# A change to a kernel

A Trainium2 kernel in raw Bass. Each change is traced through the code before it is run; then its result is given, and at the end why.

## The inputs

From the reference program:

~~~python
D_MODEL = 1024
BATCH = 1
SEQ = 1024
DEPTH = 1
N_META = 16
EPS = 1e-6
MLA_HEADS = 8
MLA_NOPE = 64
MLA_ROPE = 32
MLA_V = 64
Q_LORA = 384
KV_LORA = 256
ROPE_BASE = 10000.0
Q_BLOCK = 128
MLA_WIDTH = MLA_HEADS * MLA_V
HG_HEADS = 4
HG_DK = 128
HG_DV = 128
HG_CHUNK = 64
HG_FWIDTH = HG_HEADS * HG_DK
HG_WIDTH = HG_HEADS * HG_DV
N_GROUPS = 8
EXPERTS_PER_GROUP = 8
N_EXPERTS = N_GROUPS * EXPERTS_PER_GROUP
TOP_K = 2
D_EXPERT = 256
MOE_BLOCK = 128
IN_SIZES = (Q_LORA, KV_LORA, MLA_ROPE, HG_FWIDTH, HG_FWIDTH, HG_WIDTH, HG_WIDTH, D_MODEL, D_MODEL)
D_IN = sum(IN_SIZES)
kernel_name = 'hybrid_mla_hgrn2_hiermoe_block'
_drawn_inputs = setup_inputs
def setup_inputs(seed: int = 0) -> dict:
    key = jax.random.key(seed)
    ks = jax.random.split(key, 24)
    f32 = jnp.float32
    def nrm(k, shape, scale):
        return jax.random.normal(k, shape, f32) * scale
    def gain(k, shape):
        return 1.0 + 0.02 * jax.random.normal(k, shape, f32)
    return {
        'x': nrm(ks[0], (BATCH, SEQ, D_MODEL), 1.0),
        'meta_tokens': nrm(ks[1], (N_META, D_MODEL), 1.0),
        'attn_norm': gain(ks[2], (DEPTH, D_MODEL)),
        'w_in': nrm(ks[3], (DEPTH, D_MODEL, D_IN), D_MODEL ** -0.5),
        'q_norm': gain(ks[4], (DEPTH, Q_LORA)),
        'w_uq': nrm(ks[5], (DEPTH, Q_LORA, MLA_HEADS * (MLA_NOPE + MLA_ROPE)), Q_LORA ** -0.5),
        'kv_norm': gain(ks[6], (DEPTH, KV_LORA)),
        'w_ukv': nrm(ks[7], (DEPTH, KV_LORA, MLA_HEADS * (MLA_NOPE + MLA_V)), KV_LORA ** -0.5),
        'lb_table': nrm(ks[8], (DEPTH + 1, HG_FWIDTH), 0.5),
        'hg_norm': gain(ks[9], (DEPTH, HG_WIDTH)),
        'w_br_mla': nrm(ks[10], (DEPTH, MLA_WIDTH, D_MODEL), MLA_WIDTH ** -0.5),
        'w_br_hgrn': nrm(ks[11], (DEPTH, HG_WIDTH, D_MODEL), HG_WIDTH ** -0.5),
        'b_gate': nrm(ks[12], (DEPTH, 2, D_MODEL), 0.02),
        'w_out': nrm(ks[13], (DEPTH, D_MODEL, D_MODEL), D_MODEL ** -0.5),
        'ffn_norm': gain(ks[14], (DEPTH, D_MODEL)),
        'w_group': nrm(ks[15], (DEPTH, D_MODEL, N_GROUPS), D_MODEL ** -0.5),
        'b_group': nrm(ks[16], (DEPTH, N_GROUPS), 0.01),
        'w_route': nrm(ks[17], (DEPTH, D_MODEL, N_EXPERTS), D_MODEL ** -0.5),
        'b_route': nrm(ks[18], (DEPTH, N_EXPERTS), 0.01),
        'w1': nrm(ks[19], (DEPTH, N_EXPERTS, D_MODEL, D_EXPERT), D_MODEL ** -0.5),
        'w3': nrm(ks[20], (DEPTH, N_EXPERTS, D_MODEL, D_EXPERT), D_MODEL ** -0.5),
        'w2': nrm(ks[21], (DEPTH, N_EXPERTS, D_EXPERT, D_MODEL), D_EXPERT ** -0.5),
        'final_norm': gain(ks[22], (D_MODEL,)),
    }
def setup_inputs(seed=0):
    import zlib
    import numpy as np
    out = dict(_drawn_inputs(seed))
    spreads = {}
    factors = {'attn_norm': 3.287,
     'q_norm': 8.0,
     'kv_norm': 8.0,
     'hg_norm': 15.547,
     'b_gate': 6.649,
     'b_group': 36.88,
     'b_route': 39.944,
     'final_norm': 7.975,
     'ffn_norm': 8.0,
     'w_group': 2.729,
     'w_route': 2.915,
     'w1': 2.715}
    for name, (base, spread) in spreads.items():
        noise = np.random.default_rng([zlib.crc32(name.encode()), seed]).standard_normal(out[name].shape)
        drawn = base * np.exp(spread * noise) if base else spread * noise
        out[name] = __import__('jax').numpy.asarray(drawn.astype(out[name].dtype))
    for name, factor in factors.items():
        out[name] = (out[name] * factor).astype(out[name].dtype)
    return out
~~~

## The kernel

This version passes the check below. Parts that the changes do not touch are left out, as marked.

~~~python
from contextlib import ExitStack
import numpy as np
import concourse.bass as bass
from concourse import mybir
F32 = mybir.dt.float32
F32R = mybir.dt.float32r
I32 = mybir.dt.int32
U32 = mybir.dt.uint32
ACT = mybir.ActivationFunctionType
ALU = mybir.AluOpType
AX = mybir.AxisListType
P = 128
D = 1024
DK = D // P
SEQ = 1024
TT = SEQ // P
# ... lines 17 to 32 left out
GROUPS, PER_GROUP, EXPERTS, DE = 8, 8, 64, 256
ROWS = 4
SLOTS = 1024
CAP = 64
NBUF = 7
XB = 3
PAIRS = EXPERTS // 2
AHEAD = 3
LEAST = -3.0e38
SKIP = 4096.0
THIRDS = [(0, 352), (352, 352), (704, NT - 704)]
SWAP = [(i + ROPE // 2) % ROPE for i in range(ROPE)]
class Steps:
    def __init__(self, eng, sem):
        self.eng, self.sem, self.base, self.k = eng, sem, 0, 0
    def mark(self, ins):
        ins.then_inc(self.sem, 1)
        self.k += 1
    def link(self, ins):
        self.mark(ins)
        self.eng.wait_ge(self.sem, self.base + self.k)
    def now(self):
        return self.base + self.k
    def enter(self, i, per):
        self.outer, self.per = self.base + self.k, per
        self.base, self.k = self.outer + i * per, 0
    def leave(self, n):
        assert self.k == self.per, (self.k, self.per)
        self.base, self.k = self.outer + n * self.per, 0
class Ctx:
    def __init__(self, a, out):
        self.x, self.meta_tokens, self.attn_norm, self.w_in = a["x"], a["meta_tokens"], a["attn_norm"], a["w_in"]
        self.q_norm, self.w_uq, self.kv_norm, self.w_ukv = a["q_norm"], a["w_uq"], a["kv_norm"], a["w_ukv"]
        self.lb_table, self.hg_norm, self.b_gate = a["lb_table"], a["hg_norm"], a["b_gate"]
        self.w_br_mla, self.w_br_hgrn, self.w_out = a["w_br_mla"], a["w_br_hgrn"], a["w_out"]
        self.ffn_norm, self.w_group, self.b_group = a["ffn_norm"], a["w_group"], a["b_group"]
        self.w_route, self.b_route, self.final_norm = a["w_route"], a["b_route"], a["final_norm"]
# ... lines 70 to 72 left out
def semaphores(nc, phase):
    made = []
    def clear():
        nc.clear_and_free_semaphores(made)
        nc.all_engine_barrier()
    phase.callback(clear)
    def sem(name):
        made.append(nc.alloc_semaphore(name=name))
        return made[-1]
    return sem
# ... lines 83 to 87 left out
def mm3(pe, out, lh, ll, rh, rl, start, stop):
    pe.matmul(out, lh, rh, start=start, stop=False)
    pe.matmul(out, lh, rl, start=False, stop=False)
    return pe.matmul(out, ll, rh, start=False, stop=stop)
def phase_project(nc, g):
    NCH = SEQ // CH
    NB = 2 * DK
    with ExitStack() as ph:
        sb = lambda n, s, d=F32: ph.enter_context(nc.sbuf_tensor(n, s, d))
        sem = semaphores(nc, ph)
        w = [sb(f"h_w{b}", [P, DK, P]) for b in range(2)]
        wh = [sb(f"h_wh{b}", [P, DK, P], F32R) for b in range(2)]
        wl = [sb(f"h_wl{b}", [P, DK, P], F32R) for b in range(2)]
# ... lines 101 to 121 left out
        right = lambda n, sh: g.qkv.enter_context(nc.sbuf_tensor(n, sh, F32, side="right"))
# ... lines 123 to 127 left out
        square, gain = d1[:, 0:SEQ], gt[0][:, :]
# ... lines 129 to 132 left out
        x_in = [sem(f"h_x_in{b}") for b in range(4)]
        gain_in, meta_in, cst_in, bias_in = sem("h_gain_in"), sem("h_meta_in"), sem("h_cst_in"), sem("h_bias_in")
        sum_ok, root_ok, u_ok, u_tr, uh_ok, ul_ok = (sem("h_sum_ok"), sem("h_root_ok"), sem("h_u_ok"), sem("h_u_tr"),
                                                     sem("h_uh_ok"), sem("h_ul_ok"))
        consts, cst, lb_ok, dv = sem("h_consts"), sem("h_cst"), sem("h_lb_ok"), sem("h_dv")
        w_in = [sem(f"h_w_in{b}") for b in range(2)]
        wh_ok, wl_ok, mm = sem("h_wh_ok"), sem("h_wl_ok"), sem("h_mm")
        sig_f, f_ok, lf_ok, b_ok, vt_ok, sig_q, q_ok, sig_g, g_ok = (
            sem("h_sig_f"), sem("h_f_ok"), sem("h_lf_ok"), sem("h_b_ok"), sem("h_vt_ok"), sem("h_sig_q"), sem("h_q_ok"),
            sem("h_sig_g"), sem("h_g_ok"))
        e_ok, m_ok, vtr, v_ok, ktr, kdn_ok, s0_mm, s0_ok = (
            sem("h_e_ok"), sem("h_m_ok"), sem("h_vtr"), sem("h_v_ok"), sem("h_ktr"), sem("h_kdn_ok"), sem("h_s0_mm"),
            sem("h_s0_ok"))
# ... lines 146 to 156 left out
        block = ph.enter_context(nc.Block())
        w_src = g.w_in[0].rearrange("(p j) n -> p j n", j=DK)
# ... lines 159 to 162 left out
        bank = lambda i, a=0, n=512, rows=P: g.ps[0:rows, i * 512 + a:i * 512 + a + n]
# ... lines 164 to 177 left out
        ORDER = [0, TT, 1, 2, 3, 4, 5, 6, 7]
        place = lambda t: (META, 0) if t == TT else (P, META + t * P)
# ... lines 180 to 200 left out
            def load_x(n):
                rows, col = place(ORDER[n])
                if rows == META:
                    sp.dma_start(x[xbuf(n)][0:META, :], g.meta_tokens).then_inc(x_in[xbuf(n)], 16)
                else:
                    sp.dma_start(x[xbuf(n)], g.x[0, col - META:col - META + P, :]).then_inc(x_in[xbuf(n)], 16)
            def load_w(J):
                kind, r = JOBS[J]
                flat = w[J % 2][:, :, :].rearrange("p j n -> p (j n)")
                if kind == "p":
                    sp.dma_start(w[J % 2][:, :, 0:ROPE], w_src[:, :, C_KPE:C_KPE + ROPE]).then_inc(w_in[J % 2], 16)
                elif kind in COL:
                    sp.dma_start(w[J % 2][:, :, :], w_src[:, :, COL[kind] + r * P:COL[kind] + (r + 1) * P]).then_inc(w_in[J % 2], 16)
                elif kind in "VK":
                    part = kv_src[:, :, :, NOPE:P] if kind == "V" else kv_src[:, :, :, 0:NOPE]
                    for j in range(2):
                        sp.dma_start(flat[:, j * 512:(j + 1) * 512].rearrange("p (h c) -> p h c", h=HEADS),
                                     part[:, j, :, :]).then_inc(w_in[J % 2], 16)
                else:
                    part = q_src[:, :, :, NOPE:QH] if kind == "R" else q_src[:, :, 4 * r:4 * r + 4, 0:NOPE]
                    size = HEADS * ROPE
                    for j in range(3):
                        sp.dma_start(flat[:, j * size:(j + 1) * size].rearrange("p (h c) -> p h c", h=part.shape[2]),
                                     part[:, j, :, :]).then_inc(w_in[J % 2], 16)
# ... lines 225 to 452 left out
        def _(dve):
# ... lines 454 to 470 left out
            def low(J):
                dve.wait_ge(wh_ok, J + 1)
                dve.tensor_tensor(used(wl, J), used(w, J), used(wh, J).bitcast(F32), ALU.subtract).then_inc(wl_ok, 1)
# ... lines 474 to 576 left out
            def rotated_q(n):
# ... lines 578 to 590 left out
                ins = dve.tensor_tensor(rope_q[r][:, cols], rope_q[r][:, cols], turned_q[:, cols], ALU.add)
# ... lines 592 to 866 left out
def phase_attention(nc, g):
    with ExitStack() as ph:
        sb = lambda n, s, d=F32: ph.enter_context(nc.sbuf_tensor(n, s, d))
        sem = semaphores(nc, ph)
# ... lines 871 to 873 left out
        rest_p, rest_T = sb("t_rest_p", [P, NT]), sb("t_rest_T", [P, TT + 1, P])
# ... lines 875 to 879 left out
        pa_ok, pb_ok, pc_ok = sem("t_pa_ok"), sem("t_pb_ok"), sem("t_pc_ok")
# ... lines 881 to 891 stand in the diff
        groups = lambda i: [list(range(a, min(a + 4, i + 1))) for a in range(0, i + 1, 4)]
        steps = [(n, i) for n in range(PAIRS) for i in range(TT)]
        g_before = [sum(len(groups(i)) for _, i in steps[:k]) for k in range(len(steps) + 1)]
# ... lines 895 to 898 left out
        turned = lambda k, n, m: g.ps[:, (T_BANK + k) * 512:(T_BANK + k) * 512 + n * P].rearrange(
# ... lines 900 to 906 left out
        br = [a[0].rearrange("(j p) n -> p j n", p=P) for a in (g.w_br_mla, g.w_br_hgrn)]
        @block.sync
        def _(sp):
            def load_w(f):
                src = br[1][:, :, FILL[f] * P:(FILL[f] + 1) * P] if f < DK else br[0][:, :, (f - DK) * P:(f - DK + 1) * P]
                sp.dma_start(g.br_w[f % 2][:, :, :], src).then_inc(w_in[f % 2], 16)
# ... lines 913 to 918 left out
            for h in range(HEADS):
# ... lines 920 to 925 stand in the diff
                if f < DK - 2:
                    sp.wait_ge(f_ok, 2 * f + 2)
                    sp.dma_start(g.gates[D + FILL[f] * P:D + (FILL[f] + 1) * P, :], g.br_gate[f % 2][:, 1, :]).then_inc(stored[f % 2], 16)
# ... lines 929 to 931 left out
            for b in range(2):
# ... lines 933 to 938 stand in the diff
            def expo(k, b):
# ... lines 940 to 949 left out
            def high(k):
                n, i = steps[k]
                c, m = out_cols(i)
                act.wait_ge(o_mm, k // 2 + 1)
                act.activation(g.omTh[:, n, c:c + m], g.ps[:, O_BANK * 512:O_BANK * 512 + m], ACT.Copy).then_inc(oh_ok, 1)
# ... lines 955 to 963 left out
            for k, (n, i) in enumerate(steps):
                if k and i % 2 == 0 and k != BREAK + 1:
                    high(k - 1)
                for gi in range(len(groups(i))):
                    copy(k, 0, gi, pa_ok)
# ... lines 969 to 974 stand in the diff
                    act.wait_ge(p_tr[REST], 1)
                    act.activation(rest_T[:, 0:4, :], turned(0, 4, P), ACT.Copy).then_inc(pr_ok, 1)
# ... lines 977 to 1011 left out
            def low(k):
                n, i = steps[k]
                c0, m = out_cols(i)
                dve.wait_ge(oh_ok, k // 2 + 1)
                dve.tensor_tensor(g.omTl[:, n, c0:c0 + m], g.ps[:, O_BANK * 512:O_BANK * 512 + m],
                                  g.omTh[:, n, c0:c0 + m].bitcast(F32), ALU.subtract).then_inc(ol_ok, 1)
# ... lines 1018 to 1178 left out
def expert_loaders(g):
    up = [a[0].rearrange("e (p j) f -> p e j f", j=DK) for a in (g.w1, g.w3)]
    down = g.w2[0].rearrange("e (j p) n -> p e j n", j=2)
    def load_up(eng, e, b):
        for r in range(2):
            eng.dma_start(g.r13[b][:, r, :, :], up[r][:, bass.ds(e, 1), :, :].rearrange("p a j f -> p (a j) f")
                          ).then_inc(g.w_up_in[b], 16)
    def load_down(eng, e, b):
# ... lines 1187 to 1303 stand in the diff
                                   sb("f_not8", [P, 8]), sb("f_sel", [P, 8, 8]))
        ex8, sc, warm = sb("f_ex8", [P, 8]), sb("f_sc", [P, 16]), sb("f_warm", [P, 1])
        V = [sb(f"f_V{b}", [P, 2, 3, EXPERTS]) for b in range(2)]
        Ms = [sb(f"f_Ms{b}", [P, EXPERTS]) for b in range(2)]
        Pm = sb("f_Pm", [P, 2, P])
# ... lines 1309 to 1320 stand in the diff
            sem("f_rt_ok"), sem("f_u_ok"))
        h_tr, hT_ok, lg_mm, lg_ok, eg_ok, d_ok, ed_ok, M_ok, ga_ok, Vt_ok, Vg_ok = (
            sem("f_h_tr"), sem("f_hT_ok"), sem("f_lg_mm"), sem("f_lg_ok"), sem("f_eg_ok"), sem("f_d_ok"), sem("f_ed_ok"),
            sem("f_M_ok"), sem("f_ga_ok"), sem("f_Vt_ok"), sem("f_Vg_ok"))
        rk_mm, P_ok, oh_mm, cum_ok, slot_ok, rows_ok, warm_ok, dv, rec_out = (
            sem("f_rk_mm"), sem("f_P_ok"), sem("f_oh_mm"), sem("f_cum_ok"), sem("f_slot_ok"), sem("f_rows_ok"),
# ... lines 1327 to 1340 stand in the diff
                sp.wait_ge(h_ok, 2 * t + 2)
                sp.dma_start(g.h[t * P:(t + 1) * P, :], x[t % 2][:, :]).then_inc(h_out[t % 2], 16)
# ... lines 1343 to 1351 stand in the diff
            sp.dma_start(wr[:, :, GROUPS:R], g.w_route[0].rearrange("(j p) n -> p j n", p=P)).then_inc(cst_in, 16)
# ... lines 1353 to 1366 stand in the diff
                    sp.wait_ge(h_tr, 2 * t + 2)
# ... lines 1368 to 1391 stand in the diff
                      allow_small_or_imprecise_dtypes=True).then_inc(cst, 1)
            pool.iota(tok[:, :], pattern=[[P, TT]], base=-int(SKIP), channel_multiplier=1,
                      allow_small_or_imprecise_dtypes=True).then_inc(cst, 1)
# ... lines 1395 to 1398 left out
            pool.wait_ge(rec_z, 1)
            pool.iota(g.rec[:, :, :, 0], pattern=[[2 * P, TT], [1, 2]], base=0, channel_multiplier=2,
                      allow_small_or_imprecise_dtypes=True).then_inc(rec_z, 1)
# ... lines 1402 to 1410 stand in the diff
                settle(pool, g)
                for c in range(2):
                    pool.indirect_dma_start(out=g.table, out_offset=bass.IndirectOffsetOnAxis(ap=g.slot[:, t, c:c + 1], axis=0),
# ... lines 1414 to 1419 stand in the diff
            settle(pool, g)
            for i in range(XB - 1):
                pool.indirect_dma_start(out=xr[i], out_offset=None, in_=g.u2,
                                        in_offset=bass.IndirectOffsetOnAxis(ap=g.src[:, i:i + 1], axis=0),
                                        bounds_check=SEQ - 1, oob_is_err=False).then_inc(xr_in[i], 16)
# ... lines 1425 to 1436 stand in the diff
                act.wait_ge(ss_ok, 2 * t + 2)
                act.wait_ge(s0_ok, t + 1)
                act.activation(st[:, 3:4], st[:, 1:2], ACT.Sqrt, scale=1.0 / D, bias=st[:, 2:3]).then_inc(rt_ok, 1)
            def turned(t, q):
# ... lines 1441 to 1444 left out
            def table(t, func, n):
                if 2 * t + n:
                    act.wait_ge(warm_ok, 2 * t + n)
                act.activation(warm[:, :], g.eps[:, :], func).then_inc(warm_ok, 1)
# ... lines 1449 to 1453 left out
            def valued(t):
                one = V[t % 2]
# ... lines 1456 to 1458 left out
                for k in range(2):
                    act.activation(one[:, k, 0, :], one[:, k, 2, :], ACT.Copy, scale=tok[:, t:t + 1]).then_inc(Vt_ok, 1)
                act.wait_ge(ga_ok, t + 1)
                for k in range(2):
# ... lines 1463 to 1468 stand in the diff
                    turned(t, 0)
                square(t, 1)
                root(t)
                if t < TT - 1:
                    turned(t, 0)
# ... lines 1474 to 1489 stand in the diff
                dve.wait_ge(w_mm, 2 * t + q + 1)
                cols = slice(q * 512, (q + 1) * 512)
                dve.tensor_tensor(x[t % 2][:, cols], x[t % 2][:, cols], bank(2 * (t % 2) + q), ALU.add).then_inc(h_ok, 1)
            def first_sum(t):
                dve.wait_ge(ss_ok, 2 * t + 1)
                if t:
                    dve.wait_ge(rt_ok, t)
                dve.tensor_scalar(st[:, 2:3], st[:, 0:1], 1.0 / D, EPS, ALU.mult, ALU.add).then_inc(s0_ok, 1)
# ... lines 1498 to 1539 left out
            def place(t):
                M = V[t % 2]
                dve.wait_ge(rk_mm, t + 1)
                for k in range(2):
                    ins = dve.scalar_tensor_tensor(out=tmp[:, :], in0=M[:, k, 2, :], scalar=1.0, in1=RK, op0=ALU.mult,
                                                   op1=ALU.mult, accum_out=rank[:, k:k + 1])
                    c.link(ins)
                if t:
                    dve.wait_ge(oh_mm, t)
                for k in range(2):
                    dve.tensor_scalar(Pm[:, k, :], io128[:, :, :].rearrange("p a s -> p (a s)"), rank[:, k:k + 1], None,
                                      ALU.is_equal).then_inc(P_ok, 1)
                dve.tensor_tensor(Mcum[:, :], Mcum[:, :], Ms[t % 2][:, :], ALU.add).then_inc(cum_ok, 1)
# ... lines 1553 to 1559 stand in the diff
            for j in range(DK):
# ... lines 1561 to 1568 stand in the diff
                scaled(t)
# ... lines 1570 to 1589 left out
        def tensor(pe):
# ... lines 1591 to 1596 stand in the diff
                for j in range(4 * (n % 2), 4 * (n % 2) + 4):
                    last = mm3(pe, bank(2 * b + q), mh[b][:, j, :], ml[b][:, j, :], g.woh[:, j, q * 512:(q + 1) * 512],
# ... lines 1599 to 1601 left out
            def turn(t, q):
# ... lines 1603 to 1605 left out
                for j in range(4):
                    last = pe.transpose(bank(4 + q, j * P, P), x[t % 2][:, (4 * q + j) * P:(4 * q + j + 1) * P], g.ident[:, :])
# ... lines 1608 to 1659 left out
def experts_part(nc, g, sem):
    HALF = DE // 2
    LATE = (SLOTS // CAP - 1) * EXPERTS
    with ExitStack() as here:
        sb = lambda n, s, d=F32: here.enter_context(nc.sbuf_tensor(n, s, d))
# ... lines 1665 to 1671 stand in the diff
        y_out = [sem(f"m_y_out{b}") for b in range(XB)]
        x_tr, xT_ok, up_mm, sig_ok, prod_ok, hid_ok = (sem("m_x_tr"), sem("m_xT_ok"), sem("m_up_mm"), sem("m_sig_ok"),
                                                       sem("m_prod_ok"), sem("m_hid_ok"))
        h_tr, hT_ok, dn_mm, y_ok = sem("m_h_tr"), sem("m_hT_ok"), sem("m_dn_mm"), sem("m_y_ok")
# ... lines 1676 to 1688 left out
        gain, square = g.r2[1][:, 0, :], g.r2[1][:, 1, :]
        pair = [wide(3 + t // 2)[:, t % 2 * 2 * D:t % 2 * 2 * D + 2 * D].rearrange("p (c d) -> p c d", c=2) for t in range(TT)]
        h_in, gain_in, stored = sem("z_h_in"), sem("z_gain_in"), sem("z_stored")
        pair_in = [sem(f"z_pair_in{t}") for t in range(TT)]
        first_ok, sum_ok, ss_ok, rt_ok, rc_ok, o_ok = (sem("z_first_ok"), sem("z_sum_ok"), sem("z_ss_ok"), sem("z_rt_ok"),
                                                       sem("z_rc_ok"), sem("z_o_ok"))
        y_src = g.y.rearrange("(t c) d -> t c d", c=2)
        bank = lambda i, a=0, n=512, r0=0, r1=P: g.ps[r0:r1, i * 512 + a:i * 512 + a + n]
        late_bank = lambda i, a=0, n=512, rows=P: g.ps[0:rows, i * 512 + a:i * 512 + a + n]
        turned = lambda i, n: late_bank(i, 0, n * CAP).rearrange("p (j t) -> p j t", j=n)
# ... lines 1699 to 1785 left out
        def scalar(act):
# ... lines 1787 to 1794 left out
            for e in range(EXPERTS + 1):
# ... lines 1796 to 1800 left out
                if e >= 1:
# ... lines 1802 to 1807 stand in the diff
                                       bank(Y_BANK + (e + 1) % 2, 0, 512, CAP * q, CAP * (q + 1)), ACT.Copy,
                                       scale=g.gate[CAP * q:CAP * (q + 1), e - 1:e]).then_inc(y_ok, 1)
            def late(k, e, c):
# ... lines 1811 to 1922 left out
def phase_experts(nc, g):
# ... lines 1924 to 1933 stand in the diff
        def _(pool):
            first[1](pool)
# ... lines 1936 to 1941 stand in the diff
        def _(dve):
            first[3](dve)
# ... lines 1944 to 1955 stand in the diff
    g.table = nc.dram_tensor("slots", [EXPERTS * SLOTS, ROWS], F32, kind="Internal").ap()
    with ExitStack() as keep:
        g.most = keep.enter_context(nc.sbuf_tensor("most", [P, 1], I32))
        g.ident = keep.enter_context(nc.sbuf_tensor("ident", [P, P], F32))
# ... lines 1960 to 1965 left out
        g.ps = keep.enter_context(nc.psum_tensor("ps", [P, 8 * 512], F32))
        left = lambda st, n, sh, d=F32: st.enter_context(nc.sbuf_tensor(n, sh, d))
# ... lines 1968 to 1970 left out
        g.uTh = g.uT.enter_context(nc.sbuf_tensor("uTh", [P, DK, NT], F32R, side="right"))
        g.uTl = g.uT.enter_context(nc.sbuf_tensor("uTl", [P, DK, NT], F32R, side="right"))
        with ExitStack() as g.qkv:
# ... lines 1974 to 1977 left out
            g.br_w = [left(ring, f"br_w{b}", [P, 4, P]) for b in range(2)]
            g.br_wh = [left(ring, f"br_wh{b}", [P, 4, P], F32R) for b in range(2)]
# ... lines 1980 to 2022 stand in the diff
# ... lines 2023 to 2042 left out
~~~

## The check

Each version is built for the chip and then run in the instruction-level simulator with its race detector on. The run must end, and the outputs must be finite and agree with the reference within bounds. A version can fail by a data race, a semaphore race, a deadlock, NaN or inf, wrong values, a read of memory that it has not written, or a refusal by the build. The simulator fills memory that was never written with NaN and refuses most reads of bytes that still belong to an earlier tile. The race detector takes semaphore waits and drains, with what follows from them, as order. Queue order serves between TensorE's matmuls and transposes, except in the row-tile case below; on another engine it does not order a compute instruction's write after an earlier compute instruction's read, whatever the distance. It also counts as data races, when nothing orders them, two engines on one PSUM bank and 32-partition quadrant, reads included; two matmuls from different row tiles of one tiling mode into one bank and quadrant; and two Pool instructions in which different Q7 cores both read or both write the same 16 partitions, the cores being counted from each operand's start partition. A wait on an engine's compute instruction covers its earlier compute instructions. Most reads of SBUF or PSUM bytes last written under another tensor's name are refused, padding included.

## Change 1, to the kernel above

~~~diff
--- before.py
+++ after.py
@@ -881,11 +881,13 @@
         pr_ok, o_mm, oh_ok, ol_ok, dv = sem("t_pr_ok"), sem("t_o_mm"), sem("t_oh_ok"), sem("t_ol_ok"), sem("t_dv")
         ro_mm, rh_ok, rl_ok = sem("t_ro_mm"), sem("t_rh_ok"), sem("t_rl_ok")
         w_in, gate_in, stored = ([sem(f"t_{n}{b}") for b in range(2)] for n in ("w_in", "gate_in", "stored"))
+        table_ok, table_out = sem("t_table_ok"), sem("t_table_out")
         m_gate_in, wh_ok, wl_ok, f_mm, f_ok = sem("t_m_gate_in"), sem("t_wh_ok"), sem("t_wl_ok"), sem("t_f_mm"), sem("t_f_ok")
         block = ph.enter_context(nc.Block())
         PAIRS, REST = HEADS // 2, 2
         S_BANK, T_BANK, O_BANK, R_BANK, RO_BANK, F_BANK = (0, 2), 4, 6, 0, 3, 7
         BREAK = TT - 1
+        TABLE_PARTS = EXPERTS * SLOTS * ROWS // P // SLOTS
         FILL = list(range(2, DK)) + [0, 1]
         rows = lambda i: P - META if i == 0 else P
         qcol = lambda i: 0 if i == 0 else P * i - META
@@ -920,6 +922,10 @@
                 sp.dma_start(mask_r[h * META:(h + 1) * META, :], g.mask[0:META, 0:META]).then_inc(mask_in, 16)
             for n in range(2):
                 sp.dma_start(g.br_gate[n][:, 0, :], g.gates[n * P:(n + 1) * P, :]).then_inc(m_gate_in, 16)
+            sp.wait_ge(table_ok, 1)
+            for n in range(TABLE_PARTS):
+                sp.dma_start(g.table.rearrange("(p s) r -> p (s r)", p=P)[:, n * SLOTS:(n + 1) * SLOTS],
+                             rest_p[:, 0:SLOTS]).then_inc(table_out, 16)
             for f in range(DK):
                 sp.wait_ge(wl_ok, f + 1)
                 load_w(f + 2)
@@ -933,6 +939,7 @@
                 sp.wait_ge(w_in[b], 16 * (DK // 2 + 1))
         @block.gpsimd
         def _(pool):
+            pool.memset(rest_p[:, 0:SLOTS], SKIP).then_inc(table_ok, 1)
             pool.memset(rest_q[:, :, :], 0.0).then_inc(zeroed, 1)
         @block.scalar
         def _(act):
@@ -969,6 +976,7 @@
                 copy(k, 1, 0, pb_ok)
                 if k == BREAK:
                     act.wait_ge(mx_ok[REST], 1)
+                    act.wait_ge(table_out, 16 * TABLE_PARTS)
                     act.activation(rest_p[:, :], rest_score(0, NT), ACT.Exp, bias=negmax[:, REST:REST + 1],
                                    accum_out=total[:, REST:REST + 1]).then_inc(exp_ok[REST], 1)
                     high(k)
@@ -1187,117 +1195,105 @@
         eng.dma_start(g.r2[b][:, :, :], down[:, bass.ds(e, 1), :, :].rearrange("p a j n -> p (a j) n")
                       ).then_inc(g.w_down_in[b], 16)
     return load_up, load_down
-def phase_merge(nc, g):
-    with ExitStack() as ph:
-        sb = lambda n, s, d=F32: ph.enter_context(nc.sbuf_tensor(n, s, d))
-        sem = semaphores(nc, ph)
-        w, wh, wl = g.br_w, g.br_wh, g.br_wl
-        gate = g.br_gate + [sb(f"e_gate{b}", [P, 2, SEQ]) for b in range(2, 4)]
-        m = [sb(f"e_m{b}", [P, SEQ]) for b in range(2)]
-        wo = [sb(f"e_wo{b}", [P, 2, D]) for b in range(2)]
-        wo_in = [sem(f"e_wo_in{b}") for b in range(2)]
-        woh_ok, wol_ok = sem("e_woh_ok"), sem("e_wol_ok")
-        w_in = [sem(f"e_w_in{b}") for b in range(2)]
-        gate_in = [sem(f"e_gate_in{b}") for b in range(4)]
-        stored = [sem(f"e_stored{b}") for b in range(2)]
-        wh_ok, wl_ok, mm_ok, m_ok, dv = sem("e_wh_ok"), sem("e_wl_ok"), sem("e_mm_ok"), sem("e_m_ok"), sem("e_dv")
-        block = ph.enter_context(nc.Block())
-        bank = lambda i: g.ps[:, i * 512:(i + 1) * 512]
-        w_src = g.w_br_mla[0].rearrange("(j p) n -> p j n", p=P)
-        wo_src = g.w_out[0].rearrange("(j p) n -> p j n", p=P)
-        @block.sync
-        def _(sp):
-            def load_w(n):
-                if n >= 3:
-                    sp.wait_ge(wl_ok, n - 2)
-                sp.dma_start(w[n % 2][:, :, :], w_src[:, :, n * P:(n + 1) * P]).then_inc(w_in[n % 2], 16)
-            def load_gates(n):
-                if n >= 4:
-                    sp.wait_ge(m_ok, n - 3)
-                for r in range(2):
-                    sp.dma_start(gate[n % 4][:, r, :], g.gates[n * P + r * D:(n + 1) * P + r * D, :]).then_inc(gate_in[n % 4], 16)
-            def store(n):
-                sp.wait_ge(m_ok, n + 1)
-                sp.dma_start(g.merged[n * P:(n + 1) * P, :], m[n % 2][:, :]).then_inc(stored[n % 2], 16)
-            def load_out(n):
-                if n >= 2:
-                    sp.wait_ge(wol_ok, n - 1)
-                sp.dma_start(wo[n % 2][:, :, :], wo_src[:, 2 * n:2 * n + 2, :]).then_inc(wo_in[n % 2], 16)
-            load_w(2)
-            load_gates(2)
-            load_out(0)
-            load_w(3)
-            load_gates(3)
-            load_out(1)
-            for n in range(DK):
-                store(n)
-                if n + 4 < DK:
-                    load_w(n + 4)
-                    load_gates(n + 4)
-                if n in (1, 2):
-                    load_out(n + 1)
-            for b in range(2):
-                sp.wait_ge(stored[b], 16 * (DK // 2))
-        @block.scalar
-        def _(act):
-            def high(n):
-                if n >= 2:
-                    act.wait_ge(mm_ok, 2 * (n - 1))
-                    act.wait_ge(w_in[n % 2], 16 * ((n - 2) // 2) + 16)
-                act.activation(wh[n % 2][:, :, :], w[n % 2][:, :, :], ACT.Copy).then_inc(wh_ok, 1)
-            def high_out(n):
-                act.wait_ge(wo_in[n % 2], 16 * (n // 2) + 16)
-                act.activation(g.woh[:, 2 * n:2 * n + 2, :], wo[n % 2][:, :, :], ACT.Copy).then_inc(woh_ok, 1)
-            high(1)
-            for n in range(2, DK):
-                high(n)
-                if n < 6:
-                    high_out(n - 2)
-        @block.vector
-        def _(dve):
-            c = Steps(dve, dv)
-            def low(n):
-                dve.wait_ge(wh_ok, n)
-                dve.tensor_tensor(wl[n % 2][:, :, :], w[n % 2][:, :, :], wh[n % 2][:, :, :].bitcast(F32),
-                                  ALU.subtract).then_inc(wl_ok, 1)
-            low(1)
-            for n in range(DK):
-                if n >= 2:
-                    dve.wait_ge(gate_in[n % 4], 32 * ((n - 2) // 4) + 32)
-                    dve.wait_ge(stored[n % 2], 16 * (n // 2))
-                for q in range(2):
-                    dve.wait_ge(mm_ok, 2 * n + q + 1)
-                    cols = slice(q * 512, (q + 1) * 512)
-                    c.mark(dve.tensor_tensor(m[n % 2][:, cols], gate[n % 4][:, 0, cols], bank(2 * (n % 4) + q), ALU.mult))
-                if n + 2 < DK:
-                    low(n + 2)
-                dve.wait_ge(dv, c.now())
-                dve.tensor_tensor(m[n % 2][:, :], m[n % 2][:, :], gate[n % 4][:, 1, :], ALU.add).then_inc(m_ok, 1)
-                if n < 4:
-                    dve.wait_ge(woh_ok, n + 1)
-                    dve.tensor_tensor(g.wol[:, 2 * n:2 * n + 2, :], wo[n % 2][:, :, :],
-                                      g.woh[:, 2 * n:2 * n + 2, :].bitcast(F32), ALU.subtract).then_inc(wol_ok, 1)
-        @block.tensor
-        def _(pe):
-            for n in range(DK):
-                if n:
-                    pe.wait_ge(wl_ok, n)
-                if n >= 4:
-                    pe.wait_ge(m_ok, n - 3)
-                for q in range(2):
-                    cols = slice(q * 512, (q + 1) * 512)
-                    for j in range(4):
-                        last = mm3(pe, bank(2 * (n % 4) + q), wh[n % 2][:, j, :], wl[n % 2][:, j, :],
-                                   g.omTh[:, j, cols], g.omTl[:, j, cols], j == 0, j == 3)
-                    last.then_inc(mm_ok, 1)
+def merge_part(nc, g, sem):
+    w, wh, wl, wo, M = g.br_w, g.br_wh, g.br_wl, g.wo_raw, g.M
+    wo_in = [sem(f"e_wo_in{b}") for b in range(2)]
+    woh_ok, wol_ok = sem("e_woh_ok"), sem("e_wol_ok")
+    w_in = [sem(f"e_w_in{b}") for b in range(2)]
+    gate_in = [sem(f"e_gate_in{n}") for n in range(DK)]
+    wh_ok, wl_ok, mm_ok, g_ok, m_ok = sem("e_wh_ok"), sem("e_wl_ok"), sem("e_mm_ok"), sem("e_g_ok"), sem("e_m_ok")
+    g.m_ok, g.wol_ok, g.mm_ok = m_ok, wol_ok, mm_ok
+    bank = lambda i: g.ps[:, i * 512:(i + 1) * 512]
+    w_src = g.w_br_mla[0].rearrange("(j p) n -> p j n", p=P)
+    wo_src = g.w_out[0].rearrange("(j p) n -> p j n", p=P)
+    other = [g.br_gate[n][:, 1, :] for n in range(2)]
+    gate = [g.br_gate[0][:, 0, :], g.br_gate[1][:, 0, :], g.h_tile[0][:, :], g.h_tile[1][:, :],
+            g.br_gate[0][:, 0, :], g.br_gate[1][:, 0, :], other[0], other[1]]
+    ORDER = [(n, q) for n in range(DK - 2) for q in range(2)] + [(n, q) for q in range(2) for n in (DK - 2, DK - 1)]
+    done = lambda n, q: ORDER.index((n, q)) + 1
+    def sync(sp):
+        def load_w(n):
+            if n >= 3:
+                sp.wait_ge(wl_ok, n - 2)
+            sp.dma_start(w[n % 2][:, :, :], w_src[:, :, n * P:(n + 1) * P]).then_inc(w_in[n % 2], 16)
+        def load_gates(n):
+            if n >= 4:
+                sp.wait_ge(m_ok, done(n - 4, 1) if n < 6 else done(n - 6, 1))
+            sp.dma_start(gate[n], g.gates[n * P:(n + 1) * P, :]).then_inc(gate_in[n], 16)
+            for q in range(2):
+                sp.dma_start(M[q][:, n, :], g.gates[D + n * P:D + (n + 1) * P, q * 512:(q + 1) * 512]).then_inc(gate_in[n], 16)
+        def load_out(n):
+            if n >= 2:
+                sp.wait_ge(wol_ok, n - 1)
+            sp.dma_start(wo[n % 2][:, :, :], wo_src[:, 2 * n:2 * n + 2, :]).then_inc(wo_in[n % 2], 16)
+        load_w(2)
+        load_out(0)
+        load_gates(2)
+        load_w(3)
+        load_gates(3)
+        load_out(1)
+        load_gates(4)
+        load_w(4)
+        load_gates(6)
+        load_out(2)
+        load_gates(5)
+        load_w(5)
+        load_gates(7)
+        load_out(3)
+        load_w(6)
+        load_w(7)
+    def scalar(act):
+        def high(n):
+            if n >= 2:
+                act.wait_ge(mm_ok, done(n - 2, 1))
+                act.wait_ge(w_in[n % 2], 16 * ((n - 2) // 2) + 16)
+            act.activation(wh[n % 2][:, :, :], w[n % 2][:, :, :], ACT.Copy).then_inc(wh_ok, 1)
+        def high_out(n):
+            act.wait_ge(wo_in[n % 2], 16 * (n // 2) + 16)
+            act.activation(g.woh[:, 2 * n:2 * n + 2, :], wo[n % 2][:, :, :], ACT.Copy).then_inc(woh_ok, 1)
+        high(1)
+        for n in range(2, DK):
+            high(n)
+            if n < 6:
+                high_out(n - 2)
+    def tensor(pe):
+        for n, q in ORDER:
+            if n:
+                pe.wait_ge(wl_ok, n)
+            if n >= 4:
+                pe.wait_ge(m_ok, done(n - 4, q))
+            cols = slice(q * 512, (q + 1) * 512)
+            for j in range(4):
+                last = mm3(pe, bank(2 * (n % 4) + q), wh[n % 2][:, j, :], wl[n % 2][:, j, :], g.omTh[:, j, cols],
+                           g.omTl[:, j, cols], j == 0, j == 3)
+            last.then_inc(mm_ok, 1)
+    def merge_piece(dve, n, q):
+        cols = slice(q * 512, (q + 1) * 512)
+        one = gate[n][:, cols]
+        if n >= 2:
+            dve.wait_ge(gate_in[n], 48)
+        dve.wait_ge(mm_ok, done(n, q))
+        dve.tensor_tensor(one, one, bank(2 * (n % 4) + q), ALU.mult).then_inc(g_ok, 1)
+        dve.wait_ge(g_ok, done(n, q))
+        dve.tensor_tensor(M[q][:, n, :], one, other[n][:, cols] if n < 2 else M[q][:, n, :], ALU.add).then_inc(m_ok, 1)
+    def merge_split(dve, n):
+        for m in ((1, 2) if n == 0 else (n + 2,)):
+            dve.wait_ge(wh_ok, m)
+            dve.tensor_tensor(wl[m % 2][:, :, :], w[m % 2][:, :, :], wh[m % 2][:, :, :].bitcast(F32), ALU.subtract).then_inc(wl_ok, 1)
+        if n < 4:
+            dve.wait_ge(woh_ok, n + 1)
+            dve.tensor_tensor(g.wol[:, 2 * n:2 * n + 2, :], wo[n % 2][:, :, :], g.woh[:, 2 * n:2 * n + 2, :].bitcast(F32),
+                              ALU.subtract).then_inc(wol_ok, 1)
+    g.merge_piece, g.merge_split = merge_piece, merge_split
+    return sync, scalar, tensor
 def output_part(nc, g, sem):
     with ExitStack() as here:
-        m, mh, ml, x = g.m, g.mh, g.ml, g.h_tile
+        mh, ml, x = g.mh, g.ml, g.h_tile
+        merged = lambda t: g.M[t // 4][:, :, t % 4 * P:t % 4 * P + P]
         sb = lambda n, s, d=F32: here.enter_context(nc.sbuf_tensor(n, s, d))
         gain, hT = g.norm_gain, g.hT
         u, junk = sb("f_u", [P, D]), sb("f_junk", [P, 512])
         R = GROUPS + EXPERTS
-        FILLS = EXPERTS * SLOTS * ROWS // P // SLOTS
         wr, br, gT = sb("f_wr", [P, DK, R]), sb("f_br", [P, R]), sb("f_gT", [P, DK])
         st = sb("f_stat", [P, 4])
         lg, top, idx, not8, sel = (sb("f_lg", [P, R]), sb("f_top", [P, 2, 8]), sb("f_idx", [P, 2, 8], U32),
@@ -1309,12 +1305,10 @@
         Mcum, tmp, rank = sb("f_Mcum", [P, EXPERTS]), sb("f_tmp", [P, EXPERTS]), sb("f_rank", [P, 2])
         io8, io128, tok, upper = sb("f_io8", [P, 8]), sb("f_io128", [P, 2, EXPERTS]), sb("f_tok", [P, TT]), sb("f_upper", [P, P])
         srcf = sb("f_srcf", [P, PAIRS])
-        fill, xr, xr_in = g.fill, g.xrow, g.x_in
-        cst_in, cst, z_ok, rec_z, fill_ok, filled = (sem("f_cst_in"), sem("f_cst"), sem("f_z_ok"), sem("f_rec_z"),
-                                                     sem("f_fill_ok"), sem("f_filled"))
-        m_in = [sem(f"f_m_in{b}") for b in range(2)]
+        xr, xr_in = g.xrow, g.x_in
+        cst_in, cst, z_ok, rec_z = sem("f_cst_in"), sem("f_cst"), sem("f_z_ok"), sem("f_rec_z")
         x_in = [sem(f"f_x_in{b}") for b in range(2)]
-        h_out = [sem(f"f_h_out{b}") for b in range(2)]
+        h_out = g.h_out = [sem(f"f_h_out{b}") for b in range(2)]
         u_out = sem("f_u_out")
         mh_ok, ml_ok, wr_ok, w_mm, h_ok, ss_ok, s0_ok, rt_ok, u_ok = (
             sem("f_mh_ok"), sem("f_ml_ok"), sem("f_wr_ok"), sem("f_w_mm"), sem("f_h_ok"), sem("f_ss_ok"), sem("f_s0_ok"),
@@ -1327,14 +1321,9 @@
             sem("f_warm_ok"), sem("f_dv"), sem("f_rec_out"))
         g.rec_out, g.most_ok = rec_out, sem("f_most_ok")
         bank = lambda i, a=0, n=512: g.ps[:, i * 512 + a:i * 512 + a + n]
-        m_src = g.merged.rearrange("(j p) t -> p j t", p=P)
         LG = lambda t: bank(6 if t < TT - 1 else 0, 0, R)
         RK, LISTS = bank(6, P, EXPERTS), lambda a, n: bank(7, a, n)
         def sync(sp):
-            def load_m(t):
-                if t >= 2:
-                    sp.wait_ge(ml_ok, t - 1)
-                sp.dma_start(m[t % 2][:, :, :], m_src[:, :, t * P:(t + 1) * P]).then_inc(m_in[t % 2], 16)
             def load_x(t):
                 sp.dma_start(x[t % 2][:, :], g.x[0, t * P:(t + 1) * P, :]).then_inc(x_in[t % 2], 16)
             def store_h(t):
@@ -1343,9 +1332,6 @@
             def store_u(t):
                 sp.wait_ge(u_ok, t + 1)
                 sp.dma_start(g.u2[t * P:(t + 1) * P, :], u[:, :]).then_inc(u_out, 16)
-            for t in range(2):
-                load_m(t)
-                load_x(t)
             with nc.allow_non_contiguous_dma(reason="a small gain turned once"):
                 sp.dma_start(gT[:, :], g.ffn_norm[0].rearrange("(j p) -> p j", p=P)).then_inc(cst_in, 16)
             sp.dma_start(wr[:, :, 0:GROUPS], g.w_group[0].rearrange("(j p) n -> p j n", p=P)).then_inc(cst_in, 16)
@@ -1353,14 +1339,15 @@
             sp.dma_start(br[:, 0:GROUPS], g.b_group[0:1, :].to_broadcast([P, GROUPS])).then_inc(cst_in, 16)
             sp.dma_start(br[:, GROUPS:R], g.b_route[0:1, :].to_broadcast([P, EXPERTS])).then_inc(cst_in, 16)
             sp.dma_start(gain[:, :], g.ffn_norm[0:1, :].to_broadcast([P, D])).then_inc(cst_in, 16)
-            sp.wait_ge(fill_ok, 1)
-            for n in range(FILLS):
-                sp.dma_start(g.table.rearrange("(p s) r -> p (s r)", p=P)[:, n * SLOTS:(n + 1) * SLOTS],
-                             fill[:, :]).then_inc(filled, 16)
-            load_m(2)
+            sp.wait_ge(g.m_ok, 8)
+            load_x(0)
+            load_x(1)
+            sp.wait_ge(g.mm_ok, 2 * DK)
+            sp.wait_ge(g.m_ok, 2 * DK)
+            g.load_up(sp, 0, 0)
+            g.load_down(sp, 0, 0)
+            g.load_up(sp, 1, 1)
             for t in range(TT - 1):
-                if t + 3 < TT:
-                    load_m(t + 3)
                 store_h(t)
                 store_u(t)
                 if t + 2 < TT:
@@ -1368,24 +1355,24 @@
                     sp.wait_ge(h_out[t % 2], 16 * (t // 2 + 1))
                     load_x(t + 2)
                 if t == 0:
-                    for b in range(AHEAD):
-                        g.load_up(sp, b, b)
-                        g.load_down(sp, b, b)
+                    g.load_down(sp, 1, 1)
+                    g.load_down(sp, 2, 2)
+                elif t == 1:
+                    sp.wait_ge(ml_ok, 4)
+                    g.load_up(sp, 2, 2)
+                elif t == 5:
+                    sp.wait_ge(ml_ok, TT)
+                    g.load_up(sp, 3, 3)
             sp.wait_ge(w_mm, 2 * TT)
-            g.load_up(sp, AHEAD, AHEAD)
+            g.load_down(sp, 3, 3)
             store_u(TT - 1)
-            g.load_down(sp, AHEAD, AHEAD)
+            g.load_up(sp, 4, 4)
             store_h(TT - 1)
-            for b in range(AHEAD + 1, NBUF):
+            g.load_down(sp, 4, 4)
+            for b in range(5, NBUF):
                 g.load_up(sp, b, b)
-                if b == NBUF - 1:
-                    sp.wait_ge(u_out, 16 * TT)
-                    sp.wait_ge(h_tr, 2 * TT)
-                    for c in range(2):
-                        sp.wait_ge(h_out[c], 16 * (TT // 2))
                 g.load_down(sp, b, b)
         def gpsimd(pool):
-            pool.memset(fill[:, :], SKIP).then_inc(fill_ok, 1)
             pool.iota(io8[:, :], pattern=[[1, 8]], base=0, channel_multiplier=0,
                       allow_small_or_imprecise_dtypes=True).then_inc(cst, 1)
             pool.iota(io128[:, :, :], pattern=[[0, 2], [1, EXPERTS]], base=0, channel_multiplier=0,
@@ -1402,9 +1389,8 @@
             pool.iota(g.rec[:, :, :, 2], pattern=[[P, TT], [0, 2]], base=0, channel_multiplier=1,
                       allow_small_or_imprecise_dtypes=True).then_inc(rec_z, 1)
             pool.wait_ge(rec_z, 3)
-            pool.wait_ge(filled, 16 * FILLS)
-            for i in range(XB - 1):
-                pool.memset(xr[i], 0.0).then_inc(z_ok, 1)
+            pool.wait_ge(g.m_ok, 2 * DK)
+            pool.memset(xr[0], 0.0).then_inc(z_ok, 1)
             def record(t):
                 pool.wait_ge(slot_ok, t + 1)
                 pool.wait_ge(ga_ok, t + 1)
@@ -1414,6 +1400,8 @@
                                             in_=g.rec[:, t, c, :], in_offset=None).then_inc(rec_out, 16)
             for t in range(TT - 1):
                 record(t)
+            pool.wait_ge(u_ok, TT)
+            pool.memset(xr[1], 0.0).then_inc(z_ok, 1)
             pool.wait_ge(z_ok, XB - 1)
             pool.wait_ge(rows_ok, 2)
             pool.wait_ge(u_out, 16 * TT)
@@ -1425,12 +1413,16 @@
             record(TT - 1)
         def scalar(act):
             def split(t):
-                act.wait_ge(m_in[t % 2], 16 * (t // 2) + 16)
+                if t == 0:
+                    act.wait_ge(g.wol_ok, DK // 2)
+                act.wait_ge(g.m_ok, 14 if t < 4 else 16)
                 if t >= 2:
                     act.wait_ge(w_mm, 2 * (t - 2) + 2)
-                act.activation(mh[t % 2][:, :, :], m[t % 2][:, :, :], ACT.Copy).then_inc(mh_ok, 1)
+                act.activation(mh[t % 2][:, :, :], merged(t), ACT.Copy).then_inc(mh_ok, 1)
             def square(t, q):
                 act.wait_ge(h_ok, 2 * t + q + 1)
+                if q:
+                    act.wait_ge(ss_ok, 2 * t + 1)
                 act.activation(junk[:, :], x[t % 2][:, q * 512:(q + 1) * 512], ACT.Square,
                                accum_out=st[:, q:q + 1]).then_inc(ss_ok, 1)
             def root(t):
@@ -1463,6 +1455,7 @@
                     act.activation(one[:, k, 1, :], one[:, k, 2, :], ACT.Copy, scale=g.rec[:, t, k, 1:2]).then_inc(Vg_ok, 1)
             split(0)
             split(1)
+            table(0, ACT.Sqrt, 0)
             for t in range(TT):
                 square(t, 0)
                 if t == TT - 1:
@@ -1474,16 +1467,15 @@
                 turned(t, 1)
                 if t + 2 < TT:
                     split(t + 2)
-                table(t, ACT.Exp, 0)
+                table(t, ACT.Exp, 1)
                 shares(t)
                 valued(t)
-                table(t, ACT.Sqrt, 1)
+                table(t, ACT.Sqrt, 2)
         def vector(dve):
             c = Steps(dve, dv)
             def low(t):
                 dve.wait_ge(mh_ok, t + 1)
-                dve.tensor_tensor(ml[t % 2][:, :, :], m[t % 2][:, :, :], mh[t % 2][:, :, :].bitcast(F32),
-                                  ALU.subtract).then_inc(ml_ok, 1)
+                dve.tensor_tensor(ml[t % 2][:, :, :], merged(t), mh[t % 2][:, :, :].bitcast(F32), ALU.subtract).then_inc(ml_ok, 1)
             def add(t, q):
                 if q == 0:
                     dve.wait_ge(x_in[t % 2], 16 * (t // 2) + 16)
@@ -1553,7 +1545,15 @@
             def slots(t):
                 dve.scalar_tensor_tensor(out=g.slot[:, t, :], in0=sc[:, 4:6], scalar=float(SLOTS), in1=rank[:, :], op0=ALU.mult,
                                          op1=ALU.add).then_inc(slot_ok, 1)
+            for n in range(DK - 2):
+                g.merge_piece(dve, n, 0)
+                g.merge_piece(dve, n, 1)
+                g.merge_split(dve, n)
+            g.merge_piece(dve, DK - 2, 0)
+            g.merge_piece(dve, DK - 1, 0)
             low(0)
+            g.merge_piece(dve, DK - 2, 1)
+            g.merge_piece(dve, DK - 1, 1)
             low(1)
             dve.wait_ge(cst_in, 96)
             dve.wait_ge(cst, 5)
@@ -1561,8 +1561,11 @@
                 dve.tensor_scalar(wr[:, j, :], wr[:, j, :], gT[:, j:j + 1], None, ALU.mult).then_inc(wr_ok, 1)
             for t in range(TT):
                 add(t, 0)
-                first_sum(t)
+                if t < TT - 1:
+                    first_sum(t)
                 add(t, 1)
+                if t == TT - 1:
+                    first_sum(t)
                 if t:
                     place(t - 1)
                     slots(t - 1)
@@ -1591,6 +1594,8 @@
             def quarter(t, n):
                 b, q = t % 2, n // 2
                 if n == 0:
+                    if t == 0:
+                        pe.wait_ge(g.wol_ok, DK // 2)
                     pe.wait_ge(ml_ok, t + 1)
                 if n % 2 == 0 and t >= 2:
                     pe.wait_ge(h_ok, 2 * (t - 2) + q + 1)
@@ -1665,7 +1670,7 @@
         x, x_in = g.xrow, g.x_in
         xT = [sb(f"m_xT{b}", [P, DK, P]) for b in range(2)]
         sig = [sb(f"m_sig{b}", [P, HALF]) for b in range(2)]
-        y = [g.y_first] + [sb(f"m_y{b}", [P, D]) for b in range(1, XB)]
+        y = g.y_first + [sb(f"m_y{b}", [P, D]) for b in range(2, XB)]
         prod, hid = sb("m_prod", [P, HALF]), sb("m_hid", [P, HALF])
         hT = sb("m_hT", [P, 2, CAP])
         x_zero = sem("m_x_zero")
@@ -1802,6 +1807,8 @@
                     i, k = (e - 1) // 2, (e - 1) % 2
                     if k == 0 and i >= XB:
                         act.wait_ge(y_out[i % XB], 16 * (i // XB))
+                    elif k == 0 and i < 2:
+                        act.wait_ge(g.h_out[i], 16 * (TT // 2))
                     act.wait_ge(dn_mm, e)
                     for q in range(2):
                         act.activation(y[i % XB][CAP * k:CAP * (k + 1), q * 512:(q + 1) * 512],
@@ -1924,10 +1931,11 @@
     with ExitStack() as ph:
         sem = semaphores(nc, ph)
         g.x_in = [sem(f"x_rows_in{b}") for b in range(XB)]
-        first, then = output_part(nc, g, sem), experts_part(nc, g, sem)
+        merge, first, then = merge_part(nc, g, sem), output_part(nc, g, sem), experts_part(nc, g, sem)
         block = ph.enter_context(nc.Block())
         @block.sync
         def _(sp):
+            merge[0](sp)
             first[0](sp)
             then[0](sp)
         @block.gpsimd
@@ -1936,6 +1944,7 @@
             then[1](pool)
         @block.scalar
         def _(act):
+            merge[1](act)
             first[2](act)
             then[2](act)
         @block.vector
@@ -1944,12 +1953,12 @@
             then[3](dve)
         @block.tensor
         def _(pe):
+            merge[2](pe)
             first[4](pe)
             then[4](pe)
 def program(nc, a, out):
     g = Ctx(a, out)
     g.gates = nc.dram_tensor("gates", [2 * D, SEQ], F32, kind="Internal").ap()
-    g.merged = nc.dram_tensor("merged", [D, SEQ], F32, kind="Internal").ap()
     g.h = nc.dram_tensor("h_mid", [SEQ, D], F32, kind="Internal").ap()
     g.u2 = nc.dram_tensor("u_moe", [SEQ, D], F32, kind="Internal").ap()
     g.y = nc.dram_tensor("y_moe", [2 * SEQ, D], F32, kind="Internal").ap()
@@ -1980,43 +1989,47 @@
             g.br_wl = [left(ring, f"br_wl{b}", [P, 4, P], F32R) for b in range(2)]
             g.br_gate = [left(ring, f"br_gate{b}", [P, 2, SEQ]) for b in range(2)]
             phase_attention(nc, g)
-        wo = ExitStack()
-        g.woh = wo.enter_context(nc.sbuf_tensor("woh", [P, DK, D], F32R, side="right"))
-        g.wol = wo.enter_context(nc.sbuf_tensor("wol", [P, DK, D], F32R, side="right"))
-        phase_merge(nc, g)
         ring.close()
         om.close()
         oh.close()
-        wraw, late = ExitStack(), ExitStack()
-        g.r13 = [left(wraw, f"r13_{b}", [P, 2, DK, DE]) for b in range(AHEAD)]
-        g.r2 = [left(wraw, f"r2_{b}", [P, 2, D]) for b in range(AHEAD)]
-        wo.close()
+        late = ExitStack()
         right = lambda n, sh, d=F32: late.enter_context(nc.sbuf_tensor(n, sh, d, side="right"))
-        for b in range(AHEAD, AHEAD + 2):
-            g.r13.append(right(f"r13_{b}", [P, 2, DK, DE]))
-            g.r2.append(right(f"r2_{b}", [P, 2, D]))
-        last = right(f"r13_{NBUF - 1}", [P, 2, DK, DE])
+        place = lambda n, sh, d=F32: left(late, n, sh, d)
+        up, down = (lambda b: place(f"r13_{b}", [P, 2, DK, DE])), (lambda b: place(f"r2_{b}", [P, 2, D]))
+        with ExitStack() as early:
+            g.M = [left(early, f"e_M{q}", [P, DK, 512]) for q in range(2)]
+        r13 = {b: up(b) for b in (2, 3)}
+        r13[0], r13[1] = up(0), up(1)
+        r2 = {b: down(b) for b in (0, 1, 2)}
+        rows_0 = place("rows0", [P, D])
+        with ExitStack() as early:
+            g.wo_raw = [left(early, f"e_wo{b}", [P, 2, D]) for b in range(2)]
+        with ExitStack() as early:
+            g.mh, g.ml = [], []
+            for b in range(2):
+                g.mh.append(left(early, f"f_mh{b}", [P, DK, P], F32R))
+                g.ml.append(left(early, f"f_ml{b}", [P, DK, P], F32R))
+        r2[3], r2[6] = down(3), down(6)
+        with ExitStack() as early:
+            g.h_tile = [left(early, f"f_x{b}", [P, D]) for b in range(2)]
+            g.norm_gain, g.hT = left(early, "f_gain", [P, D]), left(early, "f_hT", [P, DK, P])
+        g.y_first = [place(f"m_y{b}", [P, D]) for b in range(2)]
+        g.xrow = [t[:, :] for t in [rows_0] + [place(f"rows{b}", [P, D]) for b in range(1, XB)]]
         g.src, g.dst, g.gate = right("src", [P, PAIRS], I32), right("dst", [P, PAIRS], I32), right("gate", [P, EXPERTS])
         g.rec, g.slot = right("rec", [P, TT, 2, ROWS]), right("slot", [P, TT, 2], I32)
         with ExitStack() as early:
-            g.fill = early.enter_context(nc.sbuf_tensor("fill", [P, SLOTS], F32, side="right"))
-        g.xrow = [right(f"rows{b}", [P, D])[:, :] for b in range(XB - 1)]
-        with ExitStack() as early:
-            g.m = [left(early, f"f_m{b}", [P, DK, P]) for b in range(2)]
-            g.mh = [left(early, f"f_mh{b}", [P, DK, P], F32R) for b in range(2)]
-            g.ml = [left(early, f"f_ml{b}", [P, DK, P], F32R) for b in range(2)]
-            g.h_tile = [left(early, f"f_x{b}", [P, D]) for b in range(2)]
-            g.norm_gain, g.hT = left(early, "f_gain", [P, D]), left(early, "f_hT", [P, DK, P])
-        g.r13 += [left(wraw, f"r13_{NBUF - 2}", [P, 2, DK, DE]), last]
-        g.r2 += [left(wraw, f"r2_{b}", [P, 2, D]) for b in range(NBUF - 2, NBUF)]
-        g.xrow.append(left(wraw, f"rows{XB - 1}", [P, D])[:, :])
-        g.y_first = left(wraw, "m_y0", [P, D])
+            g.woh = early.enter_context(nc.sbuf_tensor("woh", [P, DK, D], F32R, side="right"))
+            g.wol = early.enter_context(nc.sbuf_tensor("wol", [P, DK, D], F32R, side="right"))
+        for b in (4, 5, 6):
+            r13[b] = right(f"r13_{b}", [P, 2, DK, DE])
+            if b < 6:
+                r2[b] = right(f"r2_{b}", [P, 2, D])
+        g.r13, g.r2 = [r13[b] for b in range(NBUF)], [r2[b] for b in range(NBUF)]
         g.w_up_in = [keep.enter_context(nc.semaphore(f"w_up_in{b}")) for b in range(NBUF)]
         g.w_down_in = [keep.enter_context(nc.semaphore(f"w_down_in{b}")) for b in range(NBUF)]
         g.load_up, g.load_down = expert_loaders(g)
         phase_experts(nc, g)
         late.close()
-        wraw.close()
 _INPUTS = ["x", "meta_tokens", "attn_norm", "w_in", "q_norm", "w_uq", "kv_norm", "w_ukv", "lb_table", "hg_norm",
            "w_br_mla", "w_br_hgrn", "b_gate", "w_out", "ffn_norm", "w_group", "b_group", "w_route", "b_route",
            "w1", "w3", "w2", "final_norm"]
~~~

### Trace

1. Hunks.
 - Attention: new `table_ok` and `table_out`. Pool fills `rest_p[:, 0:SLOTS]`, SP writes the table from it, and ACT waits before overwriting `rest_p`.
 - `phase_merge` becomes `merge_part` in the experts block. It has new gate buffers, `M[0..1]` in place of DRAM `merged`, and a new ORDER.
 - `output_part`: reads `merged(t)` from M; `fill`, `m_in` and `load_m` go; weight loads are respaced; memsets of `xr[0]` and `xr[1]` are split; `square` gains a wait; `table` counts shift by one; `first_sum(7)` moves.
 - `experts_part`: `m_y1` moves to `y_first`, with an ACT wait on `h_out`.
 - `program`: SBUF is laid out anew; ring and om close before their last readers run.

2. Table fill. TABLE_PARTS = 64*1024*4/128/1024 = 2. Pool memset, `sp.wait_ge(table_ok, 1)`, two DMAs of 1024 columns, then ACT waits for 32 before its Exp writes all 1040 columns of `rest_p`. The view is [128, 2048], so both halves are covered. The full count means the data has landed, and the phase barrier orders later Pool scatters. Closed.

3. Left layout, in KiB from the common base. M0 0-16, M1 16-32; over them r13_2 and r13_3. Then r13_0 and r13_1 32-64, r2_0..2 64-88, rows0 88-92. `wo_raw` 92-108, then mh0, ml0, mh1, ml1 on the same bytes, then r2_3 and r2_6. `h_tile` 108-116, gain 116-120, hT 120-124; over those, y0 and y1 108-116, rows1 116-120, rows2 120-124.
 The old ring is 12 KiB of w/wh/wl plus 16 KiB of `br_gate` = 28. The allocations of om and oh are left out. With 32 KiB each, and closing order ring, om, oh, they sit at oh 0-32, om 32-64, ring 64-92. This fits the design exactly: M covers the dead oh, and `wo_raw` starts where the ring ends.

4. Are live om and ring bytes overwritten? `load_up(0)`, `load_down(0)` and `load_up(1)` follow `mm_ok` 16 and `m_ok` 16. `mm_ok` 16 ends PE reads of omTh, omTl, wh and wl; `m_ok` 16 ends DVE reads of gates and w. ACT reads of w precede `wh_ok`, on which DVE waited. Pool's `xr[0]` memset (88-92, gate 7) also waits for `m_ok` 16. Closed.

5. Merge order. `done`: (0,0)=1, (0,1)=2, ... (5,1)=12, (6,0)=13, (7,0)=14, (6,1)=15, (7,1)=16; DVE issues its pieces in this order.
 First trip: PE (0,0) and (0,1) need nothing; DVE pieces give `m_ok` 2; `merge_split(0)` needs `wh_ok` 2, from `high(2)`, which needs `mm_ok` 2 and w_in[0] 16. That load is SP's first. Then `woh_ok` 1 comes from `high_out(0)`.
 Middle: SP `load_w(4)` needs `wl_ok` 2, reached in split 0; `load_gates(5)` needs `m_ok` 4; `load_w(5)` needs `wl_ok` 3, from split 1; `load_out(3)` needs `wol_ok` 2, also split 1.
 Last: `load_w(7)` needs `wl_ok` 5, from split 3; split 5 makes `wl_ok` 7, on which PE (7,0) waits. No cycle.

6. Gate reuse. Gate 4 overwrites gate 0 after `m_ok` 2, gate 6 takes `other[0]` after 2, gates 5 and 7 after 4. Each `gate_in[n]` with n >= 2 gets three DMAs, 48, and the wait is for 48. In-place multiply then add is ordered by `g_ok`. M rows 0 and 1 are written by DVE from `other`, rows 2-7 by DMA and then DVE, all under M's name. `load_x(0)` and `load_x(1)` replace gates 2 and 3 after `m_ok` 8 = done(3,1). Closed.

7. Weight pieces. `high(n)` waits for `mm_ok` done(n-2,1); PE had waited for `wl_ok` n-2, so DVE's read of the old wh is past. `low` of n waits for `wh_ok` n, which implies PE has finished with the old wl. `load_w(n)` waits for `wl_ok` n-2. Closed.

8. Banks. PE (n,q) uses 2*(n%4)+q and waits for the reader of n-4. `quarter(0)` writes banks 0 and 1 after `ml_ok` 1, when only (6,1) in bank 5 and (7,1) in bank 7 may be unread; tile 1 takes 2 and 3. Transposes take banks 4 and 5 after `add`, so after all DVE merge reads. Disjoint or ordered, as the Trainium skill (PSUM) requires per bank and quadrant.

9. Does `split(0)` overwrite `wo_raw` too early? ACT waits for `wol_ok` 4, so both DVE and earlier ACT reads are finished. DVE's `low(0)` waits for `mh_ok`, which carries this order to its own write of ml0. `m_ok` 14 is (7,0), completing M0; tiles 4-7 wait for 16. M's slice `[:, :, t%4*P:...]` has shape [128,8,128], matching mh. `low(0)` precedes piece (6,1) but needs only 14. No deadlock.

10. Later weight loads. r13_2 over M0 waits for `ml_ok` 4; r13_3 over M1 waits for 8. SP waits at t=1 after issuing x 3, and at t=5 after issuing x 7, so tiles can advance. r2_3 and r2_6 over mh/ml follow `w_mm` 16. woh and wol (64 KiB on the right) are overlaid by r13_4..6 and r2_4..5 = 64 KiB, also after `w_mm` 16.

11. Rows and y. rows1 over gain: Pool waits for `u_ok` 8. rows2 over hT: its memset lines are left out, but Pool first waits for `rows_ok` 2, after routing that needs tile 7's logits and so PE's reads of hT. y0 and y1 over `h_tile`: four stores per buffer give 64, and ACT waits for 64; `dn_mm` covers PE transposes, while the gather chain covers DVE and ACT reads. The SP wait on `h_out` is removed, but y stores pass through ACT, which now holds it, before the final loads of `g.h`.

12. With `m_y1` gone, prod, hid and hT move down over f_Pm, f_Mcum, f_tmp, f_rank, f_io8 and the start of f_io128. Their writes follow the expert matmuls, which come after PE's output work and the gather fed by `rows_ok`; that covers the printed readers. The unprinted tail of DVE's routing cannot be checked further.

13. Space. Former peak of the large parts: 184 KiB plus experts locals 8192+1024+8192+1536 = 18944, giving 207360 bytes. Now 188 KiB plus output locals: u 4096, junk 2048, wr 2304, V 3072, Pm 1024, upper, io128 and Ms 1536, the rest about 1920, near 16000, giving 208512. Growth is about 1.1 KiB. With src, dst, gate, rec, slot, ident and most, about 210000 against about 212800. Unprinted persistent tensors must fit in about 3 KiB; the total cannot be formed.

14. Small waits. `table`: one initial, then 2t+1 and 2t+2, matching the increments. `square(t,1)` waits for 2t+1, ordering `junk`. `first_sum(7)` after `add(7,1)` removes a dependency and adds none, since the add needs `w_mm` 16 only. z_ok reaches 2 = XB-1.

15. No printed line gives a race or cycle. The riskiest accesses are the weight DMAs into bytes of still-read om and ring, closed by `sp.wait_ge(g.m_ok, 2 * DK)` and the `mm_ok` wait before it. Remaining doubts are the space margin and the unprinted expert lines. A pass is forecast.

Verdict before the run: it passes the check (chance of passing: 77 in 100).

### Result

The version passed the check.

## Why change 1 passed

A near version deadlocked:

~~~text
DeadlockException: Deadlock detected!
simulate(): machine quiescent with 41 timeline(s) still parked — deadlock:
  core 0 I-10638: parked on SemWait { wait: SyncWait { sync_type: semaphore, id: 134, ant_name: Some("e_wl_ok"), wait_mode: sem_ge_imm, wait_value: Some(1), wait_reg: None }, receive_overhead_ns: 29 }
  core 0 I-10656:
~~~

From that version to this one:

~~~diff
--- before.py
+++ after.py
@@ -1333,4 +1333,11 @@
                 sp.wait_ge(u_ok, t + 1)
                 sp.dma_start(g.u2[t * P:(t + 1) * P, :], u[:, :]).then_inc(u_out, 16)
+            with nc.allow_non_contiguous_dma(reason="a small gain turned once"):
+                sp.dma_start(gT[:, :], g.ffn_norm[0].rearrange("(j p) -> p j", p=P)).then_inc(cst_in, 16)
+            sp.dma_start(wr[:, :, 0:GROUPS], g.w_group[0].rearrange("(j p) n -> p j n", p=P)).then_inc(cst_in, 16)
+            sp.dma_start(wr[:, :, GROUPS:R], g.w_route[0].rearrange("(j p) n -> p j n", p=P)).then_inc(cst_in, 16)
+            sp.dma_start(br[:, 0:GROUPS], g.b_group[0:1, :].to_broadcast([P, GROUPS])).then_inc(cst_in, 16)
+            sp.dma_start(br[:, GROUPS:R], g.b_route[0:1, :].to_broadcast([P, EXPERTS])).then_inc(cst_in, 16)
+            sp.dma_start(gain[:, :], g.ffn_norm[0:1, :].to_broadcast([P, D])).then_inc(cst_in, 16)
             sp.wait_ge(g.m_ok, 8)
             load_x(0)
@@ -1415,4 +1422,6 @@
             def square(t, q):
                 act.wait_ge(h_ok, 2 * t + q + 1)
+                if q:
+                    act.wait_ge(ss_ok, 2 * t + 1)
                 act.activation(junk[:, :], x[t % 2][:, q * 512:(q + 1) * 512], ACT.Square,
                                accum_out=st[:, q:q + 1]).then_inc(ss_ok, 1)
@@ -1537,8 +1546,4 @@
                 dve.scalar_tensor_tensor(out=g.slot[:, t, :], in0=sc[:, 4:6], scalar=float(SLOTS), in1=rank[:, :], op0=ALU.mult,
                                          op1=ALU.add).then_inc(slot_ok, 1)
-            dve.wait_ge(cst_in, 96)
-            dve.wait_ge(cst, 5)
-            for j in range(DK):
-                dve.tensor_scalar(wr[:, j, :], wr[:, j, :], gT[:, j:j + 1], None, ALU.mult).then_inc(wr_ok, 1)
             for n in range(DK - 2):
                 g.merge_piece(dve, n, 0)
@@ -1551,4 +1556,8 @@
             g.merge_piece(dve, DK - 1, 1)
             low(1)
+            dve.wait_ge(cst_in, 96)
+            dve.wait_ge(cst, 5)
+            for j in range(DK):
+                dve.tensor_scalar(wr[:, j, :], wr[:, j, :], gT[:, j:j + 1], None, ALU.mult).then_inc(wr_ok, 1)
             for t in range(TT):
                 add(t, 0)
~~~

The risky place is the constants' load beside the merge, now that both share one block. SP runs `merge[0](sp)` before `first[0](sp)`, so the six `cst_in` DMAs follow `load_w(3)`, which waits for `wl_ok` 1. That count comes from `g.merge_split(dve, 0)`. DVE therefore may not wait for the constants before the merge. In this version it does not: `dve.wait_ge(cst_in, 96)` stands after `low(1)`, and six loads of 16 make exactly 96. They come before `sp.wait_ge(g.m_ok, 8)`.

The near version put that wait before the first `merge_piece`, and its `sync` lacked the six loads. DVE stopped at once and no `wl_ok` increment came. The message shows a wait for `e_wl_ok` at 1: likely SP's `load_w(3)` or PE before (1, 0), both of which wait for it.

Either repair alone would not do, by the code (not run). With the loads but the early wait, SP waits for DVE at `load_w(3)` and DVE for SP. With the late wait but no loads, DVE stops after the merge. The rule follows from the code: a queue's wait can be met only by increments that do not depend on that queue's later instructions. The message shows only that `wl_ok` never reached 1; in the near version no instruction raised `cst_in` at all, so its run does not test the cycle through `load_w(3)`.

On a chip. No chip run of this version is shown, and a pass in the simulator leaves that open.

The trace in hindsight. The forecast was right. Step 5 decided most of it: it traced `wl_ok`, `mm_ok` and `m_ok` through the merge and found no cycle, and its counts recompute. It did not join `cst_in` to that chain, the point where the near version stopped. The layout of step 3, where om and oh sit, was a guess. Steps 11 and 12 leaned on left-out lines for the third row buffer and the routing tail, and step 13 could not form the full space total. The result settles that the space suffices and that the checker finds no race in those places.

To carry over. When two phases are joined into one block, check that each wait placed before the joined part on one queue is fed by instructions that another queue can issue before it needs that part, and that the increments exist and add up to the waited count.
